# A change to a kernel

A Trainium2 kernel in Tile for eight cores. Each change is traced through the code before it is run; then its result is given, and at the end why.

## The inputs

From the reference program:

~~~python
D_MODEL = 1024
BATCH = 1
SEQ = 512
DEPTH = 2
D_FF = ((8 * D_MODEL // 3 + 127) // 128) * 128
FFN_HALF = 0.5
N_SUB = 3
ML_HEADS = 4
ML_QK = D_MODEL // 2
ML_V = D_MODEL
ML_DK = ML_QK // ML_HEADS
ML_DV = ML_V // ML_HEADS
ML_CHUNK = 64
ML_IN = 2 * ML_QK + 2 * ML_V + 2 * ML_HEADS
MB_EXPAND = 2
MB_DI = MB_EXPAND * D_MODEL
MB_HEADDIM = 64
MB_HEADS = MB_DI // MB_HEADDIM
MB_GROUPS = 4
MB_HPG = MB_HEADS // MB_GROUPS
MB_STATE = 128
MB_CONV = 4
MB_CHUNK = 128
MB_CONV_DIM = MB_DI + 2 * MB_GROUPS * MB_STATE
MB_IN = 2 * MB_DI + 2 * MB_GROUPS * MB_STATE + MB_HEADS
N_MLSTM_LAYERS = (DEPTH + 1) // 2
N_MAMBA_LAYERS = DEPTH // 2
EPS = 1e-6
kernel_name = "hybrid_mlstm_mamba2_macaron_adaln"
_drawn_inputs = setup_float32
def setup_float32(seed: int = 0) -> dict:
    key = jax.random.key(0)
    ks = jax.random.split(key, 24)
    D = D_MODEL
    nrm = lambda k, shape, fan_in: jax.random.normal(k, shape, jnp.float32) * (fan_in ** -0.5)
    u_dt = jax.random.uniform(ks[17], (N_MAMBA_LAYERS, MB_HEADS), jnp.float32)
    dt0 = jnp.exp(u_dt * (math.log(0.1) - math.log(1e-3)) + math.log(1e-3))
    ig_b = 0.5 * jax.random.normal(ks[12], (N_MLSTM_LAYERS, ML_HEADS), jnp.float32)
    fg_b = 3.0 + 3.0 * jax.random.uniform(ks[13], (N_MLSTM_LAYERS, ML_HEADS), jnp.float32)
    return {
        "x": jax.random.normal(ks[0], (BATCH, SEQ, D), jnp.float32),
        "c": jax.random.normal(ks[1], (BATCH, D), jnp.float32),
        "ada_w": 0.5 * nrm(ks[2], (DEPTH, D, 3 * N_SUB * D), D),
        "ada_b": 0.02 * jax.random.normal(ks[3], (DEPTH, 3 * N_SUB * D), jnp.float32),
        "norm_pre": 1.0 + 0.1 * jax.random.normal(ks[4], (DEPTH, N_SUB, D), jnp.float32),
        "norm_post": 1.0 + 0.1 * jax.random.normal(ks[5], (DEPTH, N_SUB, D), jnp.float32),
        "ffn_w1": nrm(ks[6], (DEPTH, 2, D, D_FF), D),
        "ffn_w3": nrm(ks[7], (DEPTH, 2, D, D_FF), D),
        "ffn_w2": nrm(ks[8], (DEPTH, 2, D_FF, D), D_FF),
        "ml_w_in": nrm(ks[9], (N_MLSTM_LAYERS, D, ML_IN), D),
        "ml_b_gate": jnp.concatenate([ig_b, fg_b], axis=-1),
        "ml_norm_w": 1.0 + 0.1 * jax.random.normal(ks[10], (N_MLSTM_LAYERS, ML_V), jnp.float32),
        "ml_w_out": nrm(ks[11], (N_MLSTM_LAYERS, ML_V, D), ML_V),
        "mb_w_in": nrm(ks[14], (N_MAMBA_LAYERS, D, MB_IN), D),
        "mb_conv_w": nrm(ks[15], (N_MAMBA_LAYERS, MB_CONV, MB_CONV_DIM), MB_CONV),
        "mb_conv_b": 0.02 * jax.random.normal(ks[16], (N_MAMBA_LAYERS, MB_CONV_DIM), jnp.float32),
        "mb_dt_bias": dt0 + jnp.log(-jnp.expm1(-dt0)),
        "mb_A_log": jnp.log(jax.random.uniform(ks[18], (N_MAMBA_LAYERS, MB_HEADS), jnp.float32, 1.0, 16.0)),
        "mb_D": 1.0 + 0.1 * jax.random.normal(ks[19], (N_MAMBA_LAYERS, MB_HEADS), jnp.float32),
        "mb_norm_w": 1.0 + 0.1 * jax.random.normal(ks[20], (N_MAMBA_LAYERS, MB_DI), jnp.float32),
        "mb_w_out": nrm(ks[21], (N_MAMBA_LAYERS, MB_DI, D), MB_DI),
    }
def setup_float32(seed=0):
    import zlib
    import numpy as np
    out = dict(_drawn_inputs(seed))
    spreads = {}
    factors = {'mb_conv_b': 8.0, 'mb_D': 2.941}
    for name, (base, spread) in spreads.items():
        noise = np.random.default_rng([zlib.crc32(name.encode()), seed]).standard_normal(out[name].shape)
        drawn = base * np.exp(spread * noise) if base else spread * noise
        out[name] = __import__('jax').numpy.asarray(drawn.astype(out[name].dtype))
    for name, factor in factors.items():
        out[name] = (out[name] * factor).astype(out[name].dtype)
    return out
def setup_inputs():
    return {k: jnp.asarray(v).astype(jnp.bfloat16) for k, v in setup_float32(0).items()}
~~~

## The kernel

This version passes the check below. Parts that the changes do not touch are left out, as marked.

~~~python
from concourse import bass, mybir
import concourse.tile as tile
BF = mybir.dt.bfloat16
F32 = mybir.dt.float32
I32 = mybir.dt.int32
AF = mybir.ActivationFunctionType
OP = mybir.AluOpType
AX = mybir.AxisListType
ALL = [list(range(8))]
EPS = 1e-6
EPS_HI = 1.0223388671875e-3
EPS_LO = 1024 * EPS - EPS_HI
NH = 2
TOK = 512 // NH
OWN = TOK // 8
NT = TOK // 128
KF = (128, 128, 96)
# ... lines 18 to 33 left out
class Net:
    def __init__(self, tc, ins, outs, const, work, psum):
        self.tc, self.nc, self.ins, self.out = tc, tc.nc, ins, outs[0]
        self.const, self.work, self.psum = const, work, psum
        self.pid = self.nc.sync.partition_id()
    def sb(self, shape, dt, name, **kw):
        return self.const.tile(shape, dt, name=name, **kw)
    def wk(self, shape, dt, name, tag=None, **kw):
        return self.work.tile(shape, dt, name=name, tag=tag or name, **kw)
    def ps(self, shape, dt=F32, name="mm", tag=None, **kw):
        return self.psum.tile(shape, dt, name=name, tag=tag or name, **kw)
    def gate(self, dmas, inst):
        if inst is None:
            return
        for d in dmas:
            self.tc.add_manual_dep(
                d.ins,
                inst.ins.name,
                mybir.DependencyInfo(mybir.DependencyClass.Sync, mybir.DependencyReason.DATA),
                reason="paced load",
            )
    def rsqrt(self, v, n, tag):
        nc = self.nc
        l = self.wk([128, n], F32, "rs_l" + tag)
        y = self.wk([128, n], F32, "rs_y" + tag)
# ... lines 59 to 74 stand in the diff
        self.identf = self.sb([128, 128], F32, "identf")
        self.trif = self.sb([128, 128], F32, "trif")
        self.trib = self.sb([128, 128], BF, "trib")
        self.negm = self.sb([128, 128], BF, "negm")
        self.onesb = self.sb([128, 128], BF, "onesb")
        self.onesf = self.sb([128, 128], F32, "onesf")
        self.zero = self.sb([128, TOK], F32, "zero")
# ... lines 82 to 89 stand in the diff
        nc.vector.memset(self.epsr[:], EPS_LO)
        nc.vector.memset(self.epsr[0:1, :], EPS_HI)
        g = nc.gpsimd
        g.affine_select(self.ident[:], self.onesb[:], pattern=[[-1, 128]], base=0, channel_multiplier=1,
                        compare_op=OP.is_equal, fill=0.0)
        g.affine_select(self.identf[:], self.onesf[:], pattern=[[-1, 128]], base=0, channel_multiplier=1,
# ... lines 96 to 100 left out
    def load_x(self):
        nc, pid = self.nc, self.pid
# ... lines 103 to 106 left out
        pt = self.ps([128, 8, 64], BF, "xT", tag="mm")
# ... lines 108 to 114 left out
    def rows(self, srcs, name):
        n = sum(k for _, k in srcs)
        st = self.sb([n, 128], BF, name + "_r")
        o = 0
        for ap, k in srcs:
            self.nc.sync.dma_start(out=st[o:o + k, :], in_=ap)
            o += k
        return st, n, name
    def cols(self, rows):
        nc = self.nc
        st, n, name = rows
        pt = self.ps([128, n], BF, name + "_p", tag="mm")
# ... lines 127 to 130 left out
    def load_small(self):
        ins, nc = self.ins, self.nc
# ... lines 133 to 137 left out
    def load_cols_dma(self):
        ins = self.ins
# ... lines 140 to 148 left out
        t = self.sb([128, 3072], BF, f"ada{l}{s}", tag="ada", bufs=2)
        d = self.nc.sync.dma_start(out=t[:], in_=self.ins["ada_w"][l, :, s * 3072:(s + 1) * 3072])
        return t, [d]
    def mods(self, l, s, adaw, out):
        nc, tc = self.nc, self.tc
        pm = self.ps([128, 24], F32, "pmod", tag="sm")
        for b in range(24):
            nc.tensor.matmul(pm[:, b:b + 1], lhsT=adaw[:, b * 128:(b + 1) * 128], rhs=self.cact[:],
                             start=True, stop=True)
        mp = self.sb([128, 24], F32, f"mp{l}{s}")
        self.mod_out = nc.vector.tensor_copy(mp[:], pm[:])
        mg = self.sb([128, 8, 24], F32, f"mg{l}{s}")
        with tc.collective(replica_groups=ALL, shared_outs=[mg[:]], sems=1, stream="m") as cc:
            inc = cc.remote_dma_broadcast_einops(mg[:], mp[:], remote_sem=cc.sems[0], repeat="R p f -> S p R f")
            cc.wait_inc(cc.sems[0], inc, acquire=[mg[:]])
        yield
        m = self.sb([128, 24], F32, f"mod{l}{s}")
        self.mod_in = nc.vector.tensor_reduce(m[:], mg[:].rearrange("p r b -> p b r"), axis=AX.X, op=OP.add)
        nc.vector.tensor_add(m[:], m[:], self.adab[l][:, s * 24:(s + 1) * 24])
        i = l * 3 + s
        gp = self.norms[:, i * 8:(i + 1) * 8]
        gq = self.norms[:, 48 + i * 8:48 + (i + 1) * 8]
        P1 = self.sb([128, 8], F32, f"P1{l}{s}")
        G = self.sb([128, 8], F32, f"G{l}{s}")
        nc.vector.scalar_tensor_tensor(P1[:], m[:, 8:16], 1.0, gp, OP.add, OP.mult)
        nc.vector.scalar_tensor_tensor(G[:], m[:, 16:24], 1.0 if s == 1 else 0.5, gq, OP.mult, OP.mult)
        out[l, s] = (P1, m, G)
# ... lines 176 to 180 left out
    def pre(self, h, mods, sub, mixer, ha):
        nc, tc = self.nc, self.tc
        x = self.x[h]
        sq = self.wk([128, 8, OWN], BF, f"sqx{h}")
# ... lines 185 to 193 left out
        _, m, _ = mods[sub]
# ... lines 195 to 203 left out
        ha[h] = t
        yield
    def a2a(self, h, part, width):
        tc = self.tc
        rec = self.wk([128, 8, width], BF, f"rec{h}", tag=f"rec{h}")
        with tc.collective(replica_groups=ALL, shared_outs=[rec[:]], sems=1, stream=f"h{h}") as cc:
            inc = cc.remote_dma_broadcast_einops(rec[:], part[:], remote_sem=cc.sems[0],
# ... lines 211 to 213 left out
    def post(self, h, rec, mod, scaled, hook):
        nc = self.nc
        _, _, G = mod
        W = 8 * OWN
        y = self.wk([128, 8, OWN], F32, f"y{h}")
        pt = self.ps([128, W], F32, "ych", tag="ch")
        py = pt[:]
# ... lines 221 to 241 left out
        sq = self.wk([128, 8, OWN], BF, f"sqy{h}")
        nc.scalar.activation(sq[:], py.rearrange("p (c f) -> p c f", c=8), AF.Square)
        nc.vector.tensor_tensor(y[:], py.rearrange("p (c f) -> p c f", c=8),
                                G[:].unsqueeze(2).to_broadcast([128, 8, OWN]), OP.mult)
        yield
        ss = self.ps([128, OWN], F32, "ssy", tag="sm")
        r = self.rsqrt(self.meansq(ss[:], sq, OWN), OWN, f"y{h}")
# ... lines 249 to 270 stand in the diff
            dst = pv[:, 2 * d:2 * d + 2]
            if d == 3:
                nc.scalar.activation(dst[:, 0], src[:, 0], AF.Identity)
                nc.vector.tensor_copy(dst[:, 1], src[:, 1])
            elif d == 1:
                nc.vector.tensor_copy(dst, src)
            else:
                nc.scalar.activation(dst, src, AF.Identity)
    def load_ffn(self, l, w):
        nc, ins = self.nc, self.ins
        t1 = self.sb([128, 8, 352], BF, f"w1_{l}{w}", tag="w1", bufs=2)
        t3 = self.sb([128, 8, 352], BF, f"w3_{l}{w}", tag="w3", bufs=2)
        t2 = self.sb([128, 3, 1024], BF, f"w2_{l}{w}", tag="w2", bufs=2)
# ... lines 284 to 289 left out
    def ffn(self, h, ha, wt, out, w1_first=False):
        nc = self.nc
        t1, t3, t2 = wt
        gs, sg = {}, {}
# ... lines 294 to 297 left out
        for (f, e), tag in zip(steps, tags):
            m = KF[f]
            w = t3 if e else t1
            p = self.ps([128, TOK], F32, "up", tag=tag)
            for c in range(8):
# ... lines 303 to 310 stand in the diff
                gs[f] = g[0:m, :]
# ... lines 312 to 318 stand in the diff
        nc, ins, pid = self.nc, self.ins, self.pid
        w = ins["ml_w_in"][0].rearrange("(c p) f -> p c f", p=128)
        hd = pid // 2
# ... lines 322 to 325 left out
        wo = self.sb([128, 1024], BF, "ml_wo")
        gt = self.sb([128, 8, 8], BF, "ml_gt")
        bg = self.sb([128, 2], BF, "ml_bg")
        nw = self.sb([128, 1], BF, "ml_nw")
        ds = [
# ... lines 331 to 341 left out
        ws = self.sb([128, 1024], BF, "ml_ws")
        def prep():
            nwf = self.sb([128, 1], F32, "ml_nwf")
            nc.vector.tensor_copy(nwf[:], nw[:])
            nc.vector.tensor_scalar(ws[:], wo[:], nwf[:], None, OP.mult)
            return q, k, v, o, ws, bg
        return prep, ds[0:2], ds[2:]
    def proj(self, ha, w, name, m=128):
        p = self.ps([128, TOK], F32, name, tag="mm")
# ... lines 351 to 386 stand in the diff
        nc.vector.tensor_scalar(mn[:], gat[:, 1, :], 0.0, None, OP.min)
        nc.vector.tensor_tensor(lf[:], mn[:], ab[:], OP.subtract)
        st["lf"].append(lf)
        pF = self.ps([128, NT], F32, "pF", tag="sm")
        for j in range(NT):
            prev = [st["lf"][t // NT][:, t % NT:t % NT + 1] for t in range(T0 + j)]
# ... lines 393 to 399 stand in the diff
        st["u"].append(u)
        yield
        prow = self.ps([128, 2, TOK], F32, "prow", tag="mm")
        for i, col in enumerate((u, F)):
            for j in range(NT):
                nc.tensor.matmul(prow[:, i, j * 128:(j + 1) * 128], lhsT=col[:, j:j + 1].to_broadcast([128, 128]),
                                 rhs=self.identf[:], start=True, stop=True)
        yield
        M = self.sb([128, TOK], F32, f"M{h}")
# ... lines 409 to 415 stand in the diff
        st["k"].append(k)
        st["v"] += vs
        pn = self.ps([128, TOK], F32, "pn", tag="acc")
        pd = self.ps([128, TOK], F32, "pden", tag="acc")
        S = T0 + NT
        for i in range(S):
            off = max(0, (i - T0)) * 128
            n = TOK - off
            psc = self.ps([128, TOK], F32, "psc", tag="mm")
# ... lines 425 to 472 stand in the diff
            nc.vector.scalar_tensor_tensor(sv[:], pss[:], scale, bias[:], OP.mult, OP.add)
        ss = sv[:].rearrange("p (s f) -> p s f", s=8)
        nc.vector.tensor_copy(hi, ss)
        nc.vector.tensor_tensor(part[:, :, 9 * OWN:10 * OWN], ss, hi, OP.subtract)
        yield from self.down(h, gs, wts, part, W)
        out[h] = self.a2a(h, part, W)
        yield
    def load_mb(self):
        nc, ins, pid = self.nc, self.ins, self.pid
# ... lines 482 to 549 stand in the diff
        else:
# ... lines 551 to 583 stand in the diff
            for i in range(n):
# ... lines 585 to 637 stand in the diff
                nc.scalar.activation(Wm[:, hd, b:b + n, :], pr[:, b:b + n, :], AF.Exp, bias=na[:, i, hd:hd + 1])
                b += n
            if h:
                pr2 = self.ps([128, TOK], F32, "prw2", tag="mm")
                for j in range(NT):
                    o = pr2[:, j * 128:(j + 1) * 128]
# ... lines 644 to 653 stand in the diff
            for e in range(2):
                hd = 2 * c + e
                o = py[64 * e:64 * e + 64, :]
                b = 0
                for i in range(NT):
                    n = NT - i
                    nc.tensor.matmul(o[:, i * 128:], lhsT=xdt[:, i, hd * 64:(hd + 1) * 64], rhs=Wm[:, hd, b:b + n, :],
                                     start=(i == 0), stop=(i == NT - 1 and not h))
# ... lines 662 to 684 stand in the diff
        yield from self.gated_out(h, ys, gates, [wout[:, 0, :], wout[:, 1, :]], 1.0 / 512, None, out)
    def finish(self, h):
        nc, tc = self.nc, self.tc
        yield
# ... lines 689 to 694 left out
        for j in range(NT):
            o = self.wk([128, 8, 128], BF, "ot")
            pt = self.ps([128, 8, 128], BF, "pot", tag="mm")
# ... lines 698 to 703 left out
def kernel(tc, ins, outs):
    with tc.tile_pool(name="const", bufs=1) as const, \
            tc.tile_pool(name="work", bufs=1) as work, \
            tc.tile_pool(name="psum", bufs=1, space=bass.MemoryType.PSUM) as psum:
        PS = {"mm": 4, "acc": 2, "sm": 1, "ch": 1}
        orig = psum.tile
        net = Net(tc, ins, outs, const, work, psum)
        net.ps = lambda shape, dt=F32, name="mm", tag=None: orig(shape, dt, name=name, tag=tag or name, bufs=PS[tag or name])
        with tc.manual_schedule(engines={mybir.EngineType.PE}):
            drive(tc, net)
def drive(tc, net):
    if True:
# ... lines 716 to 718 left out
        ada, wts, late = {}, {}, {}
        def load(sub, inst):
            ada[sub], a = net.load_ada(*sub)
            if sub[1] == 1:
                wts[sub], b, late[sub] = net.load_ml() if sub[0] == 0 else net.load_mb()
            else:
                wts[sub], b, late[sub] = net.load_ffn(sub[0], sub[1] // 2)
            net.gate(a + b, inst)
            net.w1_load = b
# ... lines 728 to 730 left out
        mods = {}
# ... lines 732 to 735 left out
        st = {"lf": [], "u": [], "M": [], "k": [], "v": []}
        ha = {}
# ... lines 738 to 740 left out
        for _ in first:
            pass
        for h in range(NH):
            for _ in pres[h]:
                pass
            if h == 0:
                net.gate(late[0, 0][0:1], net.pre_out)
        def chain(h, rec, l, s, nxt, hook):
            yield from net.post(h, rec, mods[l, s], s == 1, hook)
            if nxt:
# ... lines 751 to 793 stand in the diff
~~~

## The check

Each version is built for the chip and then run in the instruction-level simulator with its race detector on. The run must end, and the outputs must be finite and agree with the reference within bounds. A version can fail by a data race, a semaphore race, a deadlock, NaN or inf, wrong values, a read of memory that it has not written, or a refusal by the build. The simulator fills memory that was never written with NaN and refuses most reads of bytes that still belong to an earlier tile. Tile gives a tile its slot at its first write; tiles of one tag take their slots in the order in which the code first writes them, while other ready work may be reordered; a deadlock over slots is found when the kernel is built. The race detector takes semaphore waits and drains, with what follows from them, as order. Queue order serves between TensorE's matmuls and transposes, except in the row-tile case below; on another engine it does not order a compute instruction's write after an earlier compute instruction's read, whatever the distance. It also counts as data races, when nothing orders them, two engines on one PSUM bank and 32-partition quadrant, reads included; two matmuls from different row tiles of one tiling mode into one bank and quadrant; and two Pool instructions in which different Q7 cores both read or both write the same 16 partitions, the cores being counted from each operand's start partition. A wait on an engine's compute instruction covers its earlier compute instructions. Most reads of SBUF or PSUM bytes last written under another tensor's name are refused, padding included.

## Change 1, to the kernel above

~~~diff
--- before.py
+++ after.py
@@ -59,16 +59,19 @@
         nc.scalar.activation(l[:], v, AF.Ln)
         nc.scalar.activation(y[:], l[:], AF.Exp, scale=-0.5)
         return y
-    def sigmoid(self, x, bias80, tag):
+    def sigmoid(self, x, tag, bias=None):
         nc = self.nc
         m, n = x.shape[0], x.shape[-1]
-        s = self.wk([128, n], F32, tag)
-        v = s[0:m, :]
-        nc.scalar.activation(v, x, AF.Relu, bias=bias80[0:m, :])
-        nc.scalar.activation(v, v, AF.Exp, scale=-1.0, bias=self.c80[0:m, :])
+        c = self.wk([128, n], F32, tag + "c")[0:m, :]
+        v = self.wk([128, n], F32, tag)[0:m, :]
+        if bias is None:
+            nc.vector.tensor_scalar(c, x, -80.0, None, OP.max)
+        else:
+            nc.vector.tensor_scalar(c, x, bias, -80.0, OP.add, OP.max)
+        nc.scalar.activation(v, c, AF.Exp, scale=-1.0)
         nc.scalar.activation(v, v, AF.Ln, bias=1.0)
         nc.scalar.activation(v, v, AF.Exp, scale=-1.0)
-        return v
+        return c, v
     def consts(self):
         nc = self.nc
         self.ident = self.sb([128, 128], BF, "ident")
@@ -82,8 +85,6 @@
         nc.vector.memset(self.onesb[:], 1.0)
         nc.vector.memset(self.onesf[:], 1.0)
         nc.vector.memset(self.zero[:], 0.0)
-        self.c80 = self.sb([128, 1], F32, "c80")
-        nc.vector.memset(self.c80[:], 80.0)
         self.meanw = self.sb([128, 128], BF, "meanw")
         nc.vector.memset(self.meanw[:], 1.0 / 1024)
         self.epsr = self.sb([2, OWN], BF, "epsr")
@@ -249,22 +250,27 @@
         nc.vector.tensor_tensor(y[:], y[:], r[:].unsqueeze(1).to_broadcast([128, 8, OWN]), OP.mult)
         x = self.x[h]
         nc.vector.tensor_tensor(x[:], x[:], y[:], OP.add)
-    def down(self, h, srcs, wts, part, W):
+    def down(self, h, srcs, wts, part, W, split=False):
         nc = self.nc
         pv = part[:, :, 0:8 * OWN].rearrange("p s (c f) -> p c s f", c=8)
-        pds = [self.ps([128, 2, TOK], F32, "dn", tag="mm") for _ in range(4)]
+        pds = {}
         K = len(srcs)
         def mm(d, e, k):
             c = 2 * d + e
             nc.tensor.matmul(pds[d][:, e, :], lhsT=wts[k][:, c * 128:(c + 1) * 128], rhs=srcs[k],
                              start=(k == 0 and e == 0), stop=(k == K - 1 and e == 1))
-        for d in range(4):
+        def lead(d):
+            pds[d] = self.ps([128, 2, TOK], F32, "dn", tag="mm")
             for e in range(2):
                 for k in range(K - 1):
                     mm(d, e, k)
-        if K > 1:
+        if split:
+            for d in range(4):
+                lead(d)
             yield
         for d in range(4):
+            if not split:
+                lead(d)
             for e in range(2):
                 mm(d, e, K - 1)
             src = pds[d][:].rearrange("p e (s f) -> p e s f", s=8)
@@ -303,8 +309,8 @@
                 self.mark = nc.tensor.matmul(p[0:m, :], lhsT=w[:, c, f * 128:f * 128 + m], rhs=ha[:, :, c, :],
                                              start=(c == 0), stop=(c == 7))
             if e == 0:
-                sg[f] = self.sigmoid(p[0:m, :], self.c80, f"sig{f}")
-                nc.vector.tensor_tensor(sg[f], sg[f], p[0:m, :], OP.mult)
+                c, sg[f] = self.sigmoid(p[0:m, :], f"sig{f}")
+                nc.vector.tensor_tensor(sg[f], sg[f], c, OP.mult)
             else:
                 g = self.wk([128, TOK], BF, f"g{f}{h}")
                 nc.vector.tensor_tensor(g[0:m, :], sg[f], p[0:m, :], OP.mult)
@@ -312,7 +318,7 @@
             yield
         gs = [gs[f] for f in range(3)]
         part = self.wk([128, 8, 8 * OWN], BF, f"part{h}", tag=f"part{h}")
-        yield from self.down(h, gs, [t2[0:m, k, :] for k, m in enumerate(KF)], part, 8 * OWN)
+        yield from self.down(h, gs, [t2[0:m, k, :] for k, m in enumerate(KF)], part, 8 * OWN, True)
         out[h] = self.a2a(h, part, 8 * OWN)
         yield
     def load_ml(self):
@@ -351,36 +357,38 @@
         for c in range(8):
             self.nc.tensor.matmul(p[0:m, :], lhsT=w[:, c, :], rhs=ha[:, c, :, :], start=(c == 0), stop=(c == 7))
         return p
+    def toks(self, ha, c, j):
+        n = 128 // OWN
+        return ha[:, c, n * j:n * (j + 1), :].rearrange("p r f -> p (r f)")
     def mlstm(self, h, ha, wt, out, st):
         nc = self.nc
         wq, wk_, wv, wo, wout, bg = wt
         T0 = h * NT
-        pq = self.proj(ha, wq, "pq")
-        q = self.sb([128, TOK], BF, f"q{h}")
-        nc.scalar.activation(q[:], pq[:], AF.Identity, scale=128 ** -0.5)
-        yield
-        pk = self.proj(ha, wk_, "pk")
-        k = self.sb([128, TOK], BF, f"k{h}")
-        nc.vector.tensor_copy(k[:], pk[:])
-        yield
-        gat = self.wk([128, 2, NT], F32, "gat")
+        gat = self.wk([128, 2, NT], F32, f"gat_{h}")
         vs = []
         for j in range(NT):
             pv = self.ps([128, 130], F32, "pv", tag="mm")
             for c in range(8):
-                nc.tensor.matmul(pv[:], lhsT=ha[:, c, (128 // OWN) * j:(128 // OWN) * (j + 1), :].rearrange("p r f -> p (r f)"), rhs=wv[:, c, :], start=(c == 0),
-                                 stop=(c == 7))
+                nc.tensor.matmul(pv[:], lhsT=self.toks(ha, c, j), rhs=wv[:, c, :], start=(c == 0), stop=(c == 7))
             v = self.sb([128, 128], BF, f"v{T0 + j}")
+            nc.vector.tensor_tensor(gat[:, :, j], pv[:, 128:130], bg[:], OP.add)
             nc.scalar.activation(v[:], pv[:, 0:128], AF.Identity)
-            nc.vector.tensor_tensor(gat[:, :, j], pv[:, 128:130], bg[:], OP.add)
             vs.append(v)
         yield
+        pq = self.proj(ha, wq, "pq")
+        q = self.sb([128, TOK], BF, f"q{h}")
+        nc.scalar.activation(q[:], pq[:], AF.Identity, scale=128 ** -0.5)
+        yield
+        pk = self.proj(ha, wk_, "pk")
+        k = self.sb([128, TOK], BF, f"k{h}")
+        nc.vector.tensor_copy(k[:], pk[:])
+        yield
         po = self.proj(ha, wo, "po")
-        so = self.sigmoid(po[:], self.c80, "so")
+        _, so = self.sigmoid(po[:], f"sig{h}")
         yield
         lf = self.sb([128, NT], F32, f"lf{h}")
-        ab = self.wk([128, NT], F32, "lfa")
-        mn = self.wk([128, NT], F32, "lfm")
+        ab = self.wk([128, NT], F32, f"lfa_{h}")
+        mn = self.wk([128, NT], F32, f"lfm_{h}")
         nc.scalar.activation(ab[:], gat[:, 1, :], AF.Abs)
         nc.scalar.activation(ab[:], ab[:], AF.Exp, scale=-1.0)
         nc.scalar.activation(ab[:], ab[:], AF.Ln, bias=1.0)
@@ -393,7 +401,7 @@
             for i, l in enumerate(prev):
                 nc.tensor.matmul(pF[:, j:j + 1], lhsT=self.onesf[:], rhs=l, start=(i == 0), stop=False)
             nc.tensor.matmul(pF[:, j:j + 1], lhsT=self.trif[:], rhs=lf[:, j:j + 1], start=(len(prev) == 0), stop=True)
-        F = self.wk([128, NT], F32, "Fcol")
+        F = self.wk([128, NT], F32, f"Fcol_{h}")
         nc.vector.tensor_copy(F[:], pF[:])
         u = self.sb([128, NT], F32, f"u{h}")
         nc.vector.tensor_tensor(u[:], gat[:, 0, :], F[:], OP.subtract)
@@ -409,7 +417,7 @@
         init = 0.0 if h == 0 else st["M"][h - 1][:, TOK - 1:TOK]
         nc.vector.tensor_tensor_scan(M[:], prow[:, 0, :], self.zero[:], init, OP.max, OP.max)
         st["M"].append(M)
-        em = self.wk([128, TOK], F32, "em")
+        em = self.wk([128, TOK], F32, f"em_{h}")
         nc.vector.tensor_tensor(em[:], prow[:, 1, :], M[:], OP.add)
         nc.scalar.activation(em[:], em[:], AF.Exp, scale=-1.0)
         nc.vector.tensor_scalar(em[:], em[:], 1e15, None, OP.min)
@@ -425,48 +433,49 @@
             kt = st["k"][i // NT][:, (i % NT) * 128:(i % NT + 1) * 128]
             nc.tensor.matmul(psc[:, off:], lhsT=kt, rhs=q[:, off:], start=True, stop=True)
             ui = st["u"][i // NT][:, i % NT:i % NT + 1]
-            E = self.wk([128, TOK], F32, "E")
+            E = self.wk([128, TOK], F32, f"E_{h}")
             dg = off + (128 if i >= T0 else 0)
             if dg < TOK:
                 nc.scalar.activation(E[:, dg:], M[:, dg:], AF.Exp, scale=-1.0, bias=ui)
             if i >= T0:
-                ex = self.wk([128, 128], F32, "ex")
+                ex = self.wk([128, 128], F32, f"ex_{h}")
                 nc.vector.tensor_scalar(ex[:], M[:, off:off + 128], ui, 0.0, OP.subtract, OP.max)
                 nc.scalar.activation(E[:, off:off + 128], ex[:], AF.Exp, scale=-1.0)
                 nc.vector.tensor_tensor(E[:, off:off + 128], E[:, off:off + 128], self.trif[:], OP.mult)
-            P = self.wk([128, TOK], BF, "P")
+            P = self.wk([128, TOK], BF, f"P_{h}")
             nc.vector.tensor_tensor(P[:, off:], psc[:, off:], E[:, off:], OP.mult)
             nc.tensor.matmul(pn[:, off:], lhsT=st["v"][i][:], rhs=P[:, off:], start=(i == 0), stop=(i == S - 1))
             nc.tensor.matmul(pd[:, off:], lhsT=self.onesb[:], rhs=P[:, off:], start=(i == 0), stop=(i == S - 1))
             yield
-        den = self.wk([128, TOK], F32, "den")
+        den = self.wk([128, TOK], F32, f"den_{h}")
         nc.scalar.activation(den[:], pd[:], AF.Abs)
         nc.vector.tensor_tensor(den[:], den[:], em[:], OP.max)
         nc.vector.scalar_tensor_tensor(den[:], den[:], 0.5 * EPS, den[:], OP.mult, OP.mult)
-        hT = self.wk([128, TOK], F32, "hT")
+        hT = self.wk([128, TOK], F32, f"hT_{h}")
         nc.scalar.activation(hT[:], pn[:], AF.Identity)
         yield from self.gated_out(h, [hT[:]], [so], [wout[:]], 1.0 / 256, den, out)
     def gated_out(self, h, hs, gates, wts, scale, bias, out):
         nc = self.nc
         W = 8 * OWN + 2 * OWN
-        part = self.wk([128, 8, W], BF, f"partx{h}", tag=f"partx{h}")
+        part = self.wk([128, 8, W], BF, f"partx{h}", tag=f"part{h}")
         pss = self.ps([128, TOK], F32, "pss", tag="sm")
         gs = []
         for i, (t, g) in enumerate(zip(hs, gates)):
             if g is None:
-                gb = self.wk([128, TOK], BF, f"gat{i}")
+                gb = self.wk([128, TOK], BF, f"gt{i}_{h}")
                 nc.vector.tensor_copy(gb[:], t)
-                sq = self.wk([128, TOK], BF, "hsq")
+                sq = self.wk([128, TOK], BF, f"hsq{i}_{h}")
                 nc.scalar.activation(sq[:], t, AF.Square)
             else:
-                sq = self.wk([128, TOK], BF, "hsq")
+                sq = self.wk([128, TOK], BF, f"hsq{i}_{h}")
                 nc.scalar.activation(sq[:], t, AF.Square)
-                gb = self.wk([128, TOK], BF, f"gat{i}")
+                gb = self.wk([128, TOK], BF, f"gt{i}_{h}")
                 nc.vector.tensor_tensor(gb[:], t, g, OP.mult)
             nc.tensor.matmul(pss[:], lhsT=self.onesb[:], rhs=sq[:], start=(i == 0), stop=(i == len(hs) - 1))
             gs.append(gb[:])
+        yield
         hi = part[:, :, 8 * OWN:9 * OWN]
-        sv = self.wk([128, TOK], F32, "ssv")
+        sv = self.wk([128, TOK], F32, f"ssv{h}")
         if bias is None:
             nc.vector.tensor_scalar(sv[:], pss[:], scale, 0.5 * EPS, OP.mult, OP.add)
         else:
@@ -482,68 +491,86 @@
         w = ins["mb_w_in"][0].rearrange("(c p) f -> p c f", p=128)
         grp = pid // 2
         ds = []
-        rs = []
-        def ld(out, in_, to=None):
-            (ds if to is None else to).append(nc.sync.dma_start(out=out, in_=in_))
+        def ld(out, in_):
+            ds.append(nc.sync.dma_start(out=out, in_=in_))
         x = self.sb([128, 8, 256], BF, "mb_x")
         z = self.sb([128, 8, 256], BF, "mb_z")
         B = self.sb([128, 8, 128], BF, "mb_B")
         C = self.sb([128, 8, 128], BF, "mb_C")
         dtw = self.sb([128, 8, 4], BF, "mb_dt")
         wo = self.sb([128, 2, 1024], BF, "mb_wo")
+        ld(x[:], w[:, :, bass.ds(pid * 256 + 2048, 256)])
+        ld(B[:], w[:, :, bass.ds(grp * 128 + 4096, 128)])
+        ld(C[:], w[:, :, bass.ds(grp * 128 + 4608, 128)])
+        ld(dtw[:], w[:, :, bass.ds(pid * 4 + 5120, 4)])
+        ld(z[:], w[:, :, bass.ds(pid * 256, 256)])
+        ld(wo[:], ins["mb_w_out"][0].rearrange("(c p) f -> p c f", p=128))
+        ws = self.sb([128, 2, 1024], BF, "mb_ws")
+        def prep():
+            for i in range(2):
+                nc.vector.tensor_scalar(ws[:, i, :], wo[:, i, :], self.mbc[0][:, 20 + i:21 + i], None, OP.mult)
+            cols, diag, dtb, A, Dc = self.mbc
+            return x, z, B, C, dtw, ws, cols, diag, dtb, A, Dc
+        return prep, ds[0:1], ds[1:]
+    def load_mb_rows(self):
+        nc, ins, pid = self.nc, self.ins, self.pid
+        grp = pid // 2
+        ds = []
+        def ld(out, in_):
+            ds.append(nc.sync.dma_start(out=out, in_=in_))
         rows = self.sb([22, 128], BF, "mb_rows")
         for r, (name, lead) in enumerate((("mb_conv_w", 4), ("mb_conv_b", 1))):
             base = 16 * r
             for k in range(lead):
                 src = (lambda st, n: ins[name][0, k, bass.ds(st, n)]) if lead == 4 else (
                     lambda st, n: ins[name][0, bass.ds(st, n)])
-                ld(rows[base + 4 * k:base + 4 * k + 2, :], src(pid * 256, 256).rearrange("(c p) -> c p", p=128), rs)
-                ld(rows[base + 4 * k + 2:base + 4 * k + 3, :], src(grp * 128 + 2048, 128).rearrange("(c p) -> c p", p=128), rs)
-                ld(rows[base + 4 * k + 3:base + 4 * k + 4, :], src(grp * 128 + 2560, 128).rearrange("(c p) -> c p", p=128), rs)
-        ld(rows[20:22, :], ins["mb_norm_w"][0, :].rearrange("(c p) -> c p", p=128), rs)
+                ld(rows[base + 4 * k:base + 4 * k + 2, :], src(pid * 256, 256).rearrange("(c p) -> c p", p=128))
+                ld(rows[base + 4 * k + 2:base + 4 * k + 3, :], src(grp * 128 + 2048, 128).rearrange("(c p) -> c p", p=128))
+                ld(rows[base + 4 * k + 3:base + 4 * k + 4, :], src(grp * 128 + 2560, 128).rearrange("(c p) -> c p", p=128))
+        ld(rows[20:22, :], ins["mb_norm_w"][0, :].rearrange("(c p) -> c p", p=128))
         hv = self.sb([128, 3, 4], BF, "mb_hv")
         for i, nme in enumerate(("mb_dt_bias", "mb_A_log", "mb_D")):
-            ld(hv[:, i, :], ins[nme][0:1, :].to_broadcast([128, 4]), rs)
-        ld(x[:], w[:, :, bass.ds(pid * 256 + 2048, 256)])
-        ld(B[:], w[:, :, bass.ds(grp * 128 + 4096, 128)])
-        ld(C[:], w[:, :, bass.ds(grp * 128 + 4608, 128)])
-        ld(dtw[:], w[:, :, bass.ds(pid * 4 + 5120, 4)])
-        ld(z[:], w[:, :, bass.ds(pid * 256, 256)])
-        ld(wo[:], ins["mb_w_out"][0].rearrange("(c p) f -> p c f", p=128))
-        def prep():
-            pt = self.ps([128, 22], BF, "mb_rp", tag="sm")
-            nc.tensor.transpose(pt[:], rows[:], self.ident[0:22, 0:22])
-            cols = self.sb([128, 22], F32, "mb_cols")
-            nc.vector.tensor_copy(cols[:], pt[:])
-            diag = self.sb([128, 16, 128], BF, "mb_diag")
-            for i in range(16):
-                nc.vector.tensor_scalar(diag[:, i, :], self.ident[:], cols[:, i:i + 1], None, OP.mult)
-            ws = self.sb([128, 2, 1024], BF, "mb_ws")
-            for i in range(2):
-                nc.vector.tensor_scalar(ws[:, i, :], wo[:, i, :], cols[:, 20 + i:21 + i], None, OP.mult)
-            b80 = self.sb([128, 4], F32, "mb_b80")
-            nc.vector.tensor_scalar(b80[:], cols[:, 16:20], 80.0, None, OP.add)
-            dtb = self.sb([128, 4], F32, "mb_dtb")
-            nc.vector.tensor_copy(dtb[:], hv[:, 0, :])
-            A = self.sb([128, 4], F32, "mb_A")
-            nc.scalar.activation(A[:], hv[:, 1, :], AF.Exp)
-            nc.vector.tensor_scalar(A[:], A[:], -1.0, None, OP.mult)
-            Dc = self.sb([128, 2], F32, "mb_Dc")
-            for j in range(2):
-                for e in range(2):
-                    nc.vector.tensor_copy(Dc[64 * e:64 * e + 64, j:j + 1], hv[64 * e:64 * e + 64, 2, 2 * j + e:2 * j + e + 1])
-            return x, z, B, C, dtw, ws, cols, diag, dtb, A, Dc, b80
-        return prep, rs + ds[0:1], ds[1:]
+            ld(hv[:, i, :], ins[nme][0:1, :].to_broadcast([128, 4]))
+        self.mb_rows = rows, hv
+        return ds
+    def prep_mb(self):
+        nc = self.nc
+        rows, hv = self.mb_rows
+        pt = self.ps([128, 22], BF, "mb_rp", tag="sm")
+        nc.tensor.transpose(pt[:], rows[:], self.ident[0:22, 0:22])
+        cols = self.sb([128, 22], F32, "mb_cols")
+        nc.vector.tensor_copy(cols[:], pt[:])
+        diag = self.sb([128, 16, 128], BF, "mb_diag")
+        for i in range(16):
+            nc.vector.tensor_scalar(diag[:, i, :], self.ident[:], cols[:, i:i + 1], None, OP.mult)
+        dtb = self.sb([128, 4], F32, "mb_dtb")
+        nc.vector.tensor_copy(dtb[:], hv[:, 0, :])
+        A = self.sb([128, 4], F32, "mb_A")
+        nc.scalar.activation(A[:], hv[:, 1, :], AF.Exp)
+        nc.vector.tensor_scalar(A[:], A[:], -1.0, None, OP.mult)
+        Dc = self.sb([128, 2], F32, "mb_Dc")
+        for j in range(2):
+            for e in range(2):
+                nc.vector.tensor_copy(Dc[64 * e:64 * e + 64, j:j + 1], hv[64 * e:64 * e + 64, 2, 2 * j + e:2 * j + e + 1])
+        self.mbc = cols, diag, dtb, A, Dc
     def mamba(self, h, ha, wt, out, st):
         nc = self.nc
-        wx, wz, wB, wC, wdt, wout, cols, diag, dtb, A, Dc, b80 = wt
+        wx, wz, wB, wC, wdt, wout, cols, diag, dtb, A, Dc = wt
         pdt = self.ps([128, NT, 4], F32, "pdt", tag="sm")
         for j in range(NT):
             for c in range(8):
-                nc.tensor.matmul(pdt[:, j, :], lhsT=ha[:, c, (128 // OWN) * j:(128 // OWN) * (j + 1), :].rearrange("p r f -> p (r f)"), rhs=wdt[:, c, :],
-                                     start=(c == 0), stop=(c == 7))
-        dr = self.wk([128, NT, 4], F32, "dr")
+                nc.tensor.matmul(pdt[:, j, :], lhsT=self.toks(ha, c, j), rhs=wdt[:, c, :], start=(c == 0), stop=(c == 7))
+        dr = self.wk([128, NT, 4], F32, f"dr{h}")
         nc.vector.tensor_tensor(dr[:], pdt[:], dtb[:].unsqueeze(1).to_broadcast([128, NT, 4]), OP.add)
+        dt = self.wk([128, NT, 4], F32, f"dt{h}")
+        ab = self.wk([128, NT, 4], F32, f"dab{h}")
+        nc.scalar.activation(ab[:], dr[:], AF.Abs)
+        nc.scalar.activation(ab[:], ab[:], AF.Exp, scale=-1.0)
+        nc.scalar.activation(ab[:], ab[:], AF.Ln, bias=1.0)
+        nc.vector.scalar_tensor_tensor(dt[:], dr[:], 0.0, ab[:], OP.max, OP.add)
+        dA = self.wk([128, NT, 4], F32, f"dA{h}")
+        nc.vector.tensor_tensor(dA[:], dt[:], A[:].unsqueeze(1).to_broadcast([128, NT, 4]), OP.mult)
+        yield
         pre = self.sb([128, 4, TOK + 3], BF, f"pre{h}")
         if h == 0:
             nc.vector.memset(pre[:, :, 0:3], 0.0)
@@ -551,33 +578,32 @@
             nc.vector.tensor_copy(pre[:, :, 0:3], st["pre"][:, :, TOK:TOK + 3])
         st["pre"] = pre
         xc = self.sb([128, 4, TOK], BF, f"xc{h}")
-        for i, w in enumerate((wx[:, :, 0:128], wx[:, :, 128:256], wB[:], wC[:])):
-            pp = self.proj(ha, w, "pp")
+        ws = (wx[:, :, 0:128], wx[:, :, 128:256], wB[:], wC[:])
+        def proj(i):
+            pp = self.proj(ha, ws[i], "pp")
             if i % 2:
                 nc.vector.tensor_copy(pre[:, i, 3:], pp[:])
             else:
                 nc.scalar.activation(pre[:, i, 3:], pp[:], AF.Identity)
+        def conv(i):
             pc = self.ps([128, TOK], F32, "pconv", tag="mm")
             for k in range(4):
                 nc.tensor.matmul(pc[:], lhsT=diag[:, 4 * k + i, :], rhs=pre[:, i, k:k + TOK], start=(k == 0), stop=(k == 3))
-            sg = self.sigmoid(pc[:], b80[:, i:i + 1], f"sig{i % 2}")
-            nc.vector.scalar_tensor_tensor(xc[:, i, :], pc[:], cols[:, 16 + i:17 + i], sg, OP.add, OP.mult)
-            yield
+            c, sg = self.sigmoid(pc[:], f"sig{2 * h + i % 2}", cols[:, 16 + i:17 + i])
+            nc.vector.tensor_tensor(xc[:, i, :], c, sg, OP.mult)
         sz = []
-        for i in range(2):
-            pz = self.proj(ha, wz[:, :, i * 128:(i + 1) * 128], "pz")
-            s = self.wk([128, TOK], BF, f"sz{i}")
-            nc.vector.tensor_tensor(s[:], self.sigmoid(pz[:], self.c80, f"sig{i % 2}"), pz[:], OP.mult)
+        def gate(i):
+            c, sg = self.sigmoid(self.proj(ha, wz[:, :, i * 128:(i + 1) * 128], "pz")[:], f"sig{2 * h + i % 2}")
+            s = self.wk([128, TOK], BF, f"sz{i}{h}", tag=f"g{i}{h}")
+            nc.vector.tensor_tensor(s[:], c, sg, OP.mult)
             sz.append(s)
-            yield
-        dt = self.wk([128, NT, 4], F32, "dt")
-        ab = self.wk([128, NT, 4], F32, "dab")
-        nc.scalar.activation(ab[:], dr[:], AF.Abs)
-        nc.scalar.activation(ab[:], ab[:], AF.Exp, scale=-1.0)
-        nc.scalar.activation(ab[:], ab[:], AF.Ln, bias=1.0)
-        nc.vector.scalar_tensor_tensor(dt[:], dr[:], 0.0, ab[:], OP.max, OP.add)
-        dA = self.wk([128, NT, 4], F32, "dA")
-        nc.vector.tensor_tensor(dA[:], dt[:], A[:].unsqueeze(1).to_broadcast([128, NT, 4]), OP.mult)
+        proj(2)
+        yield
+        proj(3)
+        yield
+        conv(2)
+        proj(0)
+        yield
         pa = self.ps([128, NT + 1, 4], F32, "pa", tag="sm")
         for j in range(NT + 1):
             n = min(j, NT)
@@ -585,53 +611,33 @@
                 nc.tensor.matmul(pa[:, j, :], lhsT=self.onesf[:], rhs=dA[:, i, :], start=(i == 0), stop=(j == NT and i == n - 1))
             if j < NT:
                 nc.tensor.matmul(pa[:, j, :], lhsT=self.trif[:], rhs=dA[:, j, :], start=(n == 0), stop=True)
-        a = self.wk([128, NT + 1, 4], F32, "acol")
+        a = self.wk([128, NT + 1, 4], F32, f"acol{h}")
         nc.vector.tensor_copy(a[:], pa[:])
-        na = self.wk([128, NT, 4], F32, "nacol")
+        na = self.wk([128, NT, 4], F32, f"nacol{h}")
         nc.vector.tensor_scalar(na[:], a[:, 0:NT, :], -1.0, None, OP.mult)
-        hi = self.wk([128, NT, 4], BF, "ahi")
-        lo = self.wk([128, NT, 4], BF, "alo")
+        hi = self.wk([128, NT, 4], BF, f"ahi{h}")
+        lo = self.wk([128, NT, 4], BF, f"alo{h}")
         nc.vector.tensor_copy(hi[:], a[:, 0:NT, :])
         nc.vector.tensor_tensor(lo[:], a[:, 0:NT, :], hi[:], OP.subtract)
-        yield
-        xdt = self.wk([128, NT, 256], BF, "xdt")
-        xdt_f = []
-        for j in range(NT):
-            px = self.ps([128, 3, 128], BF, "px", tag="mm")
-            for i in range(3):
-                nc.tensor.transpose(px[:, i, :], xc[:, i, j * 128:(j + 1) * 128], self.ident[:])
-            nc.vector.tensor_tensor(
-                xdt[:, j, :].rearrange("p (h d) -> p h d", h=4), px[:, 0:2, :].rearrange("p c (h d) -> p (c h) d", h=2),
-                dt[:, j, :].unsqueeze(2).to_broadcast([128, 4, 64]), OP.mult)
-            bt = self.wk([128, 128], BF, f"btok{j}")
-            nc.scalar.activation(bt[:], px[:, 2, :], AF.Identity)
-            xdt_f.append(bt)
+        conv(3)
+        proj(1)
+        yield
+        conv(0)
+        yield
+        conv(1)
         yield
         blocks = [(i, j) for i in range(NT) for j in range(i, NT)]
         NB = len(blocks)
-        cb = self.wk([128, NB, 128], BF, "cb")
-        pcb = self.ps([128, NB, 128], F32, "pcb", tag="mm")
-        b0 = 0
-        for i in range(NT):
-            n = NT - i
-            nc.tensor.matmul(pcb[:, b0:b0 + n, :], lhsT=xc[:, 2, i * 128:(i + 1) * 128], rhs=xc[:, 3, i * 128:TOK],
-                             start=True, stop=True)
-            b0 += n
-        nc.vector.tensor_copy(cb[:], pcb[:])
-        yield
-        Wm = self.wk([128, 4, NB, 128], BF, "Wm")
-        cex = self.wk([128, 4, TOK], BF, "cex") if h else None
-        for hd in range(4):
+        Wm = self.wk([128, 4, NB, 128], BF, f"Wm{h}")
+        cex = self.wk([128, 4, TOK], BF, f"cex{h}") if h else None
+        def rows(hd):
             pr = self.ps([128, NB, 128], F32, "prw", tag="mm")
-            b = 0
-            for i in range(NT):
-                for j in range(i, NT):
-                    o = pr[:, b, :]
-                    nc.tensor.matmul(o, lhsT=hi[:, j, hd:hd + 1].to_broadcast([128, 128]), rhs=self.ident[:], start=True, stop=False)
-                    nc.tensor.matmul(o, lhsT=lo[:, j, hd:hd + 1].to_broadcast([128, 128]), rhs=self.ident[:], start=False, stop=(i != j))
-                    if i == j:
-                        nc.tensor.matmul(o, lhsT=self.ident[:], rhs=self.negm[:], start=False, stop=True)
-                    b += 1
+            for b, (i, j) in enumerate(blocks):
+                o = pr[:, b, :]
+                nc.tensor.matmul(o, lhsT=hi[:, j, hd:hd + 1].to_broadcast([128, 128]), rhs=self.ident[:], start=True, stop=False)
+                nc.tensor.matmul(o, lhsT=lo[:, j, hd:hd + 1].to_broadcast([128, 128]), rhs=self.ident[:], start=False, stop=(i != j))
+                if i == j:
+                    nc.tensor.matmul(o, lhsT=self.ident[:], rhs=self.negm[:], start=False, stop=True)
             b = 0
             for i in range(NT):
                 n = NT - i
@@ -644,10 +650,46 @@
                     nc.tensor.matmul(o, lhsT=hi[:, j, hd:hd + 1].to_broadcast([128, 128]), rhs=self.ident[:], start=True, stop=False)
                     nc.tensor.matmul(o, lhsT=lo[:, j, hd:hd + 1].to_broadcast([128, 128]), rhs=self.ident[:], start=False, stop=True)
                 nc.scalar.activation(cex[:, hd, :], pr2[:], AF.Exp)
-            yield
-        nc.vector.tensor_tensor(Wm[:], Wm[:], cb[:].unsqueeze(1).to_broadcast([128, 4, NB, 128]), OP.mult)
+        rows(0)
+        yield
+        rows(1)
+        yield
+        cb = self.wk([128, NB, 128], BF, f"cb{h}")
+        pcb = self.ps([128, NB, 128], F32, "pcb", tag="mm")
+        b0 = 0
+        for i in range(NT):
+            n = NT - i
+            nc.tensor.matmul(pcb[:, b0:b0 + n, :], lhsT=xc[:, 2, i * 128:(i + 1) * 128], rhs=xc[:, 3, i * 128:TOK],
+                             start=True, stop=True)
+            b0 += n
+        nc.vector.tensor_copy(cb[:], pcb[:])
+        rows(2)
+        yield
+        rows(3)
+        yield
+        xdt = self.wk([128, NT, 256], BF, f"xdt{h}")
+        btok = []
+        for j in range(NT):
+            px = self.ps([128, 3, 128], BF, "px", tag="mm")
+            for i in range(3):
+                nc.tensor.transpose(px[:, i, :], xc[:, i, j * 128:(j + 1) * 128], self.ident[:])
+            nc.vector.tensor_tensor(
+                xdt[:, j, :].rearrange("p (h d) -> p h d", h=4), px[:, 0:2, :].rearrange("p c (h d) -> p (c h) d", h=2),
+                dt[:, j, :].unsqueeze(2).to_broadcast([128, 4, 64]), OP.mult)
+            if h < NH - 1:
+                bt = self.wk([128, 128], BF, f"btok{j}{h}")
+                nc.scalar.activation(bt[:], px[:, 2, :], AF.Identity)
+                btok.append(bt)
+        yield
+        for p in range(2):
+            v = Wm[:, 2 * p:2 * p + 2]
+            nc.vector.tensor_tensor(v, v, cb[:].unsqueeze(1).to_broadcast([128, 2, NB, 128]), OP.mult)
         if h:
             nc.vector.tensor_tensor(cex[:], cex[:], xc[:, 3, :].unsqueeze(1).to_broadcast([128, 4, TOK]), OP.mult)
+        gate(0)
+        yield
+        gate(1)
+        yield
         ys, gates = [], []
         for c in range(2):
             py = self.ps([128, TOK], F32, "py", tag="acc")
@@ -662,23 +704,23 @@
                     b += n
                 if h:
                     nc.tensor.matmul(o, lhsT=st["state"][:, hd * 64:(hd + 1) * 64], rhs=cex[:, hd, :], start=False, stop=True)
-            y = self.wk([128, TOK], F32, f"ym{c}")
+            y = self.wk([128, TOK], F32, f"ym{c}{h}", tag=f"{('em', 'E')[c]}_{h}")
             nc.vector.scalar_tensor_tensor(y[:], xc[:, c, :], Dc[:, c:c + 1], py[:], OP.mult, OP.add)
             nc.vector.tensor_tensor(y[:], y[:], sz[c][:], OP.mult)
             ys.append(y[:])
             gates.append(None)
-            yield
+        yield
         if h < NH - 1:
             assert h == 0 and NH == 2
-            ws = self.wk([128, NT, 4], F32, "wsd")
-            nc.vector.tensor_tensor(ws[:], a[:, NT:NT + 1, :].to_broadcast([128, NT, 4]), a[:, 0:NT, :], OP.subtract)
-            nc.scalar.activation(ws[:], ws[:], AF.Exp)
+            wsd = self.wk([128, NT, 4], F32, "wsd")
+            nc.vector.tensor_tensor(wsd[:], a[:, NT:NT + 1, :].to_broadcast([128, NT, 4]), a[:, 0:NT, :], OP.subtract)
+            nc.scalar.activation(wsd[:], wsd[:], AF.Exp)
             pst = self.ps([128, 256], F32, "pst", tag="mm")
             for j in range(NT):
-                xw = self.wk([128, 4, 64], BF, "xw")
+                xw = self.wk([128, 4, 64], BF, f"xw{j}")
                 nc.vector.tensor_tensor(xw[:], xdt[:, j, :].rearrange("p (h d) -> p h d", h=4),
-                                        ws[:, j, :].unsqueeze(2).to_broadcast([128, 4, 64]), OP.mult)
-                nc.tensor.matmul(pst[:], lhsT=xdt_f[j][:], rhs=xw[:].rearrange("p h d -> p (h d)"), start=(j == 0), stop=(j == NT - 1))
+                                        wsd[:, j, :].unsqueeze(2).to_broadcast([128, 4, 64]), OP.mult)
+                nc.tensor.matmul(pst[:], lhsT=btok[j][:], rhs=xw[:].rearrange("p h d -> p (h d)"), start=(j == 0), stop=(j == NT - 1))
             state = self.sb([128, 256], BF, f"state{h}")
             nc.vector.tensor_copy(state[:], pst[:])
             st["state"] = state
@@ -751,43 +793,72 @@
                 yield from net.pre(h, mods, nxt, nxt[1] == 1, ha)
             else:
                 yield from net.finish(h)
-        PLAN = {"f": (2, 3, 5), "l": (3, 4, 5), "m": (2, 3, 5)}
-        MODS = {"f": 5, "l": 4, "m": 6}
+        PLAN = {
+            "f0": "AwAAlAAAmAA" + "BBBqBqBBqBB",
+            "f": "AAApApAAmpAA" + "BBBqBqBBqBB",
+            "fr": "AAApApAArmpAA" + "BBBqBqBBqBB",
+            "l": "AAApApAmApAABABABBBBqBBqBBqBB",
+            "m": "AAApApAApAmAAABABABABABABABABBBBqBBqBqBBBB",
+        }
         pend = None
-        hold = [None]
         ready = {subs[0]: wts[subs[0]]()}
         for n, (l, s) in enumerate(subs):
             nxt = subs[n + 1] if n + 1 < len(subs) else None
-            kind = "f" if s != 1 else ("l" if l == 0 else "m")
-            for h in range(NH):
-                out = {}
-                if kind == "f":
-                    main = net.ffn(h, ha[h], ready[l, s], out, n == 0 and h == 0)
-                elif kind == "l":
-                    main = net.mlstm(h, ha[h], ready[l, s], out, st)
-                else:
-                    main = net.mamba(h, ha[h], ready[l, s], out, st)
-                for i, _ in enumerate(main):
-                    if n == 0 and h == 0 and i == 0:
-                        net.gate(late[0, 0][1:], net.mark)
-                    if n == 0 and h == 0 and i == 2:
-                        load(nxt, net.mark)
-                    if pend and i in PLAN[kind]:
-                        next(pend, None)
-                    if h == 0 and nxt and i == MODS[kind]:
-                        mg = net.mods(*nxt, ada[nxt], mods)
-                        next(mg)
-                        ready[nxt] = wts[nxt]()
-                if h == 0 and nxt:
-                    for _ in mg:
-                        pass
-                for _ in pend or ():
-                    pass
-                def hook(inst, n=n, h=h, nxt=nxt):
+            kind = ("f0" if n == 0 else "fr" if n == 2 else "f") if s != 1 else ("l" if l == 0 else "m")
+            out, gens = {}, {}
+            def gen(h):
+                if h not in gens:
+                    if s != 1:
+                        gens[h] = net.ffn(h, ha[h], ready[l, s], out, n == 0 and h == 0)
+                    elif l == 0:
+                        gens[h] = net.mlstm(h, ha[h], ready[l, s], out, st)
+                    else:
+                        gens[h] = net.mamba(h, ha[h], ready[l, s], out, st)
+                return gens[h]
+            def hook(h, n=n, nxt=nxt):
+                def f(inst):
                     if h == 0 and nxt:
                         net.gate(late[nxt], inst)
+                    if h == 0 and n == 1:
+                        net.gate(net.load_mb_rows(), inst)
                     if h == 1 and n + 2 < len(subs):
                         load(subs[n + 2], inst)
-                pend = chain(h, out[h], l, s, nxt, hook)
+                return f
+            mine, mg = None, None
+            for t in PLAN[kind] + "!":
+                if t in "B!" and pend:
+                    for _ in pend:
+                        pass
+                    pend = None
+                if t == "A":
+                    next(gen(0), None)
+                elif t == "B":
+                    next(gen(1), None)
+                elif t == "p" and pend:
+                    next(pend, None)
+                elif t == "q":
+                    if mine is None:
+                        for _ in gens[0]:
+                            pass
+                        for _ in mg or ():
+                            pass
+                        mine = chain(0, out[0], l, s, nxt, hook(0))
+                    next(mine, None)
+                elif t == "m" and nxt:
+                    mg = net.mods(*nxt, ada[nxt], mods)
+                    next(mg)
+                    ready[nxt] = wts[nxt]()
+                elif t == "r":
+                    net.prep_mb()
+                elif t == "w":
+                    net.gate(late[0, 0][1:], net.mark)
+                elif t == "l":
+                    load(nxt, net.mark)
+            for h in range(NH):
+                for _ in gen(h):
+                    pass
+            for _ in mine:
+                pass
+            pend = chain(1, out[1], l, s, nxt, hook(1))
         for _ in pend:
             pass
~~~

### Trace

1. The hunks in order.
 - `sigmoid`: new signature, a second work tile tagged `tag + "c"`, Relu replaced by a VectorE max.
 - `consts`: `c80` removed.
 - `down`: the four `mm` PSUM tiles are taken in `lead(d)`, and the yield happens only with `split`.
 - `ffn`: new sigmoid call, `split=True`.
 - `mlstm`: the gate projection comes first; work tags carry `_{h}`.
 - `gated_out`: `part` uses tag `part{h}`; per-half tags; a yield sits while `pss` (tag `sm`) is unread.
 - `load_mb`: split into `load_mb`, `load_mb_rows`, `prep_mb`.
 - `mamba`: reordered into short steps; `sz` takes `g{i}{h}`, `ym` takes `em_{h}`/`E_{h}`.
 - `drive`: letter plans interleave both halves.

2. Sigmoid. `tensor_scalar(c, x, -80.0, None, OP.max)` reads one PSUM tensor and writes fp32 SBUF. With a bias it takes `cols[:, 16+i:17+i]`, a [128,1] fp32 pointer scalar, and an immediate. The Trainium skill's VectorE page allows both kinds of scalar. At c = -80, exp(80) is about 5.5e34, finite in fp32. The old Relu form computed the same value. The product `c * sg` differs from x·sigmoid(x) only below -80, where both are about zero. For f = 2, m = 96, `c` and `v` are both cut to 0:96. Closed for the printed callers; whether an unprinted line still calls the old form or reads `c80` cannot be seen.

3. `down`. In Mamba K = 2, and the order within one d is (e0,k0), (e1,k0), (e0,k1), (e1,k1). Only the first has `start`; (e1,k0) finds clear bits in its own columns and overwrites. A [128,2,256] fp32 tile is 2048 bytes, one bank. With K = 1 `lead` issues no matmul and `mm(d,0,0)` carries the start. Does `split` starve the four `mm` slots? All four are held from `lead` to the next step of the same half. In `f`, the A count is 3, p, 1, p, 2, m, p, then A7 and A8 adjacent; the B part ends `qBB`, so B7 and B8 are adjacent. This takes six upward steps from `steps`, set in unprinted lines; the three `KF` pieces times two weights give six. No PE instruction wanting `mm` lies between.

4. The mLSTM steps. Yields for h = 0: values/gates 1, q 2, k 3, o 4, lf/u 5, prow 6, blocks 7 and 8 (S = 2), `pss` 9, end 10. For h = 1, S = 4 gives 7 to 10, then 11 and 12. Plan `l` runs A1–A8, B1, A9, B2, A10, B3–B6, q, B7 B8, q, B9 B10, q, B11 B12. Could `acc` (two slots) deadlock, since PE keeps code order? The last `pn`/`pd` matmuls of h = 0 are at A8, their readers at A9, and the second pair starts at B7. There is no cycle. `st["lf"]`, `st["u"]`, `st["M"]` and `st["k"]` are appended for h = 0 by A7, and first needed for h = 1 at B5.

5. `pss` across the yield. Tag `sm` has one slot. Between A9 and A10 stands only B2, a `proj` in `mm`. Even with another `sm` user there, `sv` needs only earlier matmuls. In h = 1, B11 and B12 are adjacent. `den_{h}` and `gt0_{h}` are per half, so nothing overwrites them meanwhile.

6. `so` now lives in `sig{h}`, from step 4 to `gated_out`. Does another first write of `sig0` or `sig1` precede its last read? The post and pre code that is printed uses no such tag, and the following FFN starts after both generators are drained. B4 takes `sig1`, not `sig0`. Closed.

7. Mamba steps. Yields: 1 dt/dA; 2 and 3 proj 2, 3; 4 conv 2 and proj 0; 5 `pa`, conv 3, proj 1; 6, 7 conv 0, 1; 8 to 11 rows and `cb`; 12 `xdt`; 13, 14 gates; 15 `ys`; 16 `pss`; 17 end. Every conv follows its own projection: 2 after step 2, 3 after 3, 0 after 4, 1 after 5. `rows` needs `hi`, `lo`, `na`, written in step 5. `cb` needs `xc[:,2]` and `xc[:,3]`, from steps 4 and 5. `xdt` needs `xc` 0 to 2 and `dt`.

8. The carry between halves. B2 copies `st["pre"][:, :, TOK:TOK + 3]`, all four channels. Plan `m` gives B its first step only after h = 0 has passed m and three further A's, beyond A5 where the last projection is traced. `st["state"]` is set in A16; it is first read at B15, after all seven BA pairs. Both reads are therefore traced after their writers, and Tile orders them. `btok` is kept only for h = 0, the only half that forms a state.

9. Mamba slots. `sig{2h + i % 2}` goes 0, 1, 0, 1, 0, 1 within a half, each consumed in its own step. `sm` tiles `pdt` and `pa` are copied out in their step; `pss` of h = 0 spans one B step that is a convolution. `py` is complete within step 15, so two `acc` slots serve. `em_h`, `E_h` and `g{i}{h}` belong to earlier, finished sublayers, with the same shapes and dtypes. The `px[:, 2, :]` left unread for h = 1 harms nothing.

10. `part{h}` shared by 4096-byte and 5120-byte tiles. Does a send read stale padding? FFN writes all 8·OWN columns through `pv`. `gated_out` writes 0..8·OWN, `hi` and `lo`. Each view covers its own tile, and the next first write waits for the former tile's accessors.

11. Loads. `m` needs `ada[nxt]`, made by `hook(1)` of the previous sublayer. New `f` has two p's before m; the old `f` had three, but old `l` also had only two with the same `post`, so two reach the hook. `load_mb_rows` runs in `hook(0)` at n = 1, `prep_mb` at n = 2 by `r`, and `self.mbc` is read by `prep` at n = 3, whose returned tuple `mamba` unpacks at n = 4. The row DMAs fill 0..15, 16..19 and 20..21 of the 22 rows before the transpose. `late[nxt]` exists before `hook(0)`, since load came through `l` or an earlier pend.

12. The plan driver. First B drains `pend`; the first q drains `gens[0]` and `mg`, so `mods[nxt]` exists before `chain(0)` reaches `pre`. `hook(h)` binds its half. `ch` holds one chain at a time because pend ends before `mine` starts. Unprinted lines of `post` may use `mod_in`; that effect cannot be read.

13. Space. Growth is about 20 KiB in per-half tiles, less about 13 KiB for `partx`, `ym`, `sz` and the old `so`; visible weights come near 80 KiB against roughly 208. No shortage is indicated.

14. PSUM banks. Swapping `gat` and `v` leaves ACT and DVE on one `pv` tile, which Tile serialises as before. The sigmoid now has one PSUM reader less.

15. Weighing. No failure follows from the printed lines. The riskiest new access is h = 1 reading `st["pre"]` and `st["state"]` while the halves interleave; the plan's lead of about ten A steps, with A16 ahead of B15, closes it. What remains is `acc`/`sm` slot order, checked above, and unseen callers of `c80`. The forecast is a pass.

Verdict before the run: it passes the check (chance of passing: 82 in 100).

### Result

The version passed the check.

## Why change 1 passed

A near version deadlocked:

~~~text
concourse.bass_interp.DeadlockException: Deadlock detected!
Tile prw_2502 (needed by I-2503, InstMatmult from kernel.py::632) is waiting for a slot of tag 'mm' of pool 'psum' (bufs=4); all of that tag's slots are held by dn_2488, dn_2489, dn_2490, dn_2491.
If the tiles on a line above must be live at the same time, raise bufs= for their tag or give some of them another tag.
Core 0, ins I-2042, InstDMACopy from kernel.py::287 deadlocked waiting for instruction I-2613, InstMatmult from kernel.py::240 to complete in instruction I-2042
Core 0, ins I-2043, InstDMACopy from kernel.py::288 deadlocked waiting for instruction I-2613, InstMatmult from kernel.py::240 to complete in instruction I-2043
[cut]
~~~

From that version to this one:

~~~diff
--- before.py
+++ after.py
@@ -251,8 +251,8 @@
         x = self.x[h]
         nc.vector.tensor_tensor(x[:], x[:], y[:], OP.add)
-    def down(self, h, srcs, wts, part, W):
+    def down(self, h, srcs, wts, part, W, split=False):
         nc = self.nc
         pv = part[:, :, 0:8 * OWN].rearrange("p s (c f) -> p c s f", c=8)
-        pds = [self.ps([128, 2, TOK], F32, "dn", tag="mm") for _ in range(4)]
+        pds = {}
         K = len(srcs)
         def mm(d, e, k):
@@ -260,11 +260,16 @@
             nc.tensor.matmul(pds[d][:, e, :], lhsT=wts[k][:, c * 128:(c + 1) * 128], rhs=srcs[k],
                              start=(k == 0 and e == 0), stop=(k == K - 1 and e == 1))
-        for d in range(4):
+        def lead(d):
+            pds[d] = self.ps([128, 2, TOK], F32, "dn", tag="mm")
             for e in range(2):
                 for k in range(K - 1):
                     mm(d, e, k)
-        if K > 1:
+        if split:
+            for d in range(4):
+                lead(d)
             yield
         for d in range(4):
+            if not split:
+                lead(d)
             for e in range(2):
                 mm(d, e, K - 1)
@@ -314,5 +319,5 @@
         gs = [gs[f] for f in range(3)]
         part = self.wk([128, 8, 8 * OWN], BF, f"part{h}", tag=f"part{h}")
-        yield from self.down(h, gs, [t2[0:m, k, :] for k, m in enumerate(KF)], part, 8 * OWN)
+        yield from self.down(h, gs, [t2[0:m, k, :] for k, m in enumerate(KF)], part, 8 * OWN, True)
         out[h] = self.a2a(h, part, 8 * OWN)
         yield
~~~

The place that could most easily break is `mm`, which has four slots. `down` writes four `dn` tiles of that tag, and `tc.manual_schedule(engines={mybir.EngineType.PE})` keeps matmuls in code order. Any yield between the leading matmuls of all four `dn` tiles and the first of their finishing matmuls therefore leaves no slot for another half's tile.

In the near version `if K > 1: yield` applied to Mamba too, where K is 2. Under plan `m`, the first half's seventeenth step then stops with all four `dn` tiles written. The next letter is the second half's eighth step, `rows(0)`, whose `prw` needs an `mm` slot. The finishing matmuls come only when `q` drains `gens[0]`, after that `prw` in PE order. The message names `prw_2502` waiting and `dn_2488` to `dn_2491` holding; that these are those two halves is likely. Its DMA lines are followers.

Now `gated_out` calls `down` without `split`: each `lead(d)` is followed at once by its last matmuls and copy, so no `dn` crosses a step. The FFN passes `True`, but `f0`, `f` and `fr` all end in `AA` and the B parts in `BB`, so steps 7 and 8 of a half stay adjacent. The rule comes from the code and the message: a slot returns only after its tile's readers.

On a chip. No chip run of this version is shown, and a pass in the simulator leaves that open.

The trace in hindsight. The forecast was right. Step 3 decided it: it asked whether `split` starves the four `mm` slots and closed that for plan `f` with adjacent steps 7 and 8. The recounts of `f0` and `fr` agree. It did not ask what the unsplit Mamba call prevents, the yield between A17 and B8; step 7 merely counts no such yield, and step 15 names only `acc` and `sm`. Step 3's six FFN steps rest on left-out `steps`, and step 13's weight total is an estimate, with some of the mLSTM weights' shapes not printed. The result settles the doubts in steps 2, 11, 12 and 13 about unseen callers, hooks, `mod_in` and space, for this check.

To carry over. When generators are interleaved by a plan and PE keeps code order, list the PSUM tiles still unread at each yield and check that the other generator's steps before the resume find a free slot of that tag. A yield harmless between adjacent steps can deadlock under another plan.
